# A change to a kernel

A Trainium2 kernel in raw Bass. Each change is traced through the code before it is run; then its result is given, and at the end why.

## The inputs

From the reference program:

~~~python
D_MODEL = 1024
BATCH = 1
SEQ = 1024
DEPTH = 1
MIX_WIDTH = D_MODEL
SB_HEADS = 8
SB_HEAD_DIM = 64
SB_WIDTH = SB_HEADS * SB_HEAD_DIM
SB_SCALE = SB_HEAD_DIM ** -0.5
MLA_HEADS = 4
QK_NOPE = 128
QK_ROPE = 64
V_DIM = 128
Q_LORA = 256
KV_LORA = 128
MLA_WIDTH = MLA_HEADS * V_DIM
MLA_SCALE = (QK_NOPE + QK_ROPE) ** -0.5
ROPE_BASE = 10000.0
IN_COLS = 3 * SB_WIDTH + Q_LORA + KV_LORA + QK_ROPE
D_FF = 4 * D_MODEL
BLOCK_Q = 128
NORM_EPS = 1e-6
_first_inputs = first_inputs
_narrow_inputs = first_inputs
MEM_LEN = 256
BRANCH_WIDTH = 512
N_BRANCHES = 5
GDN_HEADS = 4
GDN_HEAD_DIM = 128
GDN_CONV = 4
GDN_CHUNK = 64
CONF_WIDTH = 31
SWA_Q_HEADS = 8
SWA_KV_HEADS = 2
SWA_HEAD_DIM = 64
WINDOW = 128
REL_BUCKETS = 32
REL_MAX_DIST = 128
LRU_BLOCKS = 8
LRU_BLOCK_W = BRANCH_WIDTH // LRU_BLOCKS
LRU_CONV = 4
LRU_C = 8.0
XATTN_HEADS = 4
XATTN_HEAD_DIM = BRANCH_WIDTH // XATTN_HEADS
IN_COLS_2 = sum(SPLIT_SIZES)
_first_inputs_2 = second_inputs
def setup_inputs(seed=0):
    out = dict(first_inputs(seed))
    for name, value in second_inputs(seed + 1).items():
        if name != "x":
            out[name + "_2"] = value
    return out
def setup_inputs(seed=0):
    import zlib
    import numpy as np
    out = dict(_drawn_inputs(seed))
    spreads = {}
    factors = {'g_pre_2': 3.256,
     'g_post_2': 6.338,
     'b_in_2': 7.649,
     'a_log_2': 3.627,
     'a_dt_bias_2': 2.75,
     'a_norm_g_2': 26.596,
     'b_dw_b_2': 2.77,
     'b_ln_g_2': 29.917,
     'b_ln_b_2': 32.864,
     'c_sinks_2': 200.0,
     'rel_bias_2': 200.0,
     'd_conv_b_2': 62.376,
     'd_w_a_2': 64.0,
     'd_b_a_2': 64.0,
     'd_w_x_2': 64.0,
     'd_b_x_2': 42.896,
     'd_lambda_2': 56.408,
     'g_mem_2': 4.809,
     'd_conv_w_2': 8.0}
    for name, (base, spread) in spreads.items():
        noise = np.random.default_rng([zlib.crc32(name.encode()), seed]).standard_normal(out[name].shape)
        drawn = base * np.exp(spread * noise) if base else spread * noise
        out[name] = __import__('jax').numpy.asarray(drawn.astype(out[name].dtype))
    for name, factor in factors.items():
        out[name] = (out[name] * factor).astype(out[name].dtype)
    return out
~~~

## The kernel

This version passes the check below. Parts that the changes do not touch are left out, as marked.

~~~python
from collections import namedtuple
from contextlib import ExitStack, contextmanager
from math import pi
import numpy as np
import concourse.bass as bass
from concourse import mybir
F32 = mybir.dt.float32
I32 = mybir.dt.int32
F32R = mybir.dt.float32r
ALU = mybir.AluOpType
ACT = mybir.ActivationFunctionType
AX = mybir.AxisListType
P = 128
S = 1024
NB = S // P
D = 1024
DC = D // P
HALF = 512
QUARTER = S // 4
F_FF = 4 * D
SB_H, SB_D = 8, 64
MLA_H, NOPE, ROPE = 4, 128, 64
MLA_SCALE = float((NOPE + ROPE) ** -0.5)
Q_LORA, KV_LORA = 256, 128
MEM = 256
BW = 512
# ... lines 27 to 32 left out
C_ID = 0
# ... lines 34 to 37 left out
C_NGE = C_NONE + P
C_NCAUSAL = C_NGE + P
# ... lines 40 to 43 left out
C_LVL = C_QS + 8
# ... lines 45 to 60 left out
    half = ROPE // 2
# ... lines 62 to 81 left out
A_CONST = 0
A_PAR = A_CONST + C_W + -C_W % 8
A_SMALL = A_PAR + PAR_W + -PAR_W % 8
A_RES = A_SMALL + 80
A_SPLIT = A_RES + DC * S
A_WORK = A_SPLIT + 2 * DC * S
A_Y = A_WORK + 6 * S
# ... lines 89 to 92 left out
        self.hi, self.lo = hi, lo
    def __getitem__(self, key):
        return Split(self.hi[key], self.lo[key])
class Mem:
    def __init__(self, nc):
        self.nc = nc
        self.base = nc.sbuf_base + (-nc.sbuf_base) % 32
        self.ps = nc.alloc_psum_tensor("psum", [P, 8, HALF], F32)[:, :, :]
# ... lines 101 to 110 left out
        self.weights = Split(self.at("w_hi", A_WORK + 2 * S, F32R, 2, S), self.at("w_lo", A_WORK + 4 * S, F32R, 2, S))
    def at(self, name, column, dtype, *shape):
        t = self.nc.alloc_sbuf_tensor_at(f"{name}_{self.nc.next_id()}", [P] + list(shape), dtype,
                                         offset=self.base + 4 * column)
        return t[(slice(None),) * (len(shape) + 1)]
    def c(self, at, w=P):
        return self.const[:, at:at + w]
    def p(self, name, k=0, w=1):
        at = PAR[name][0] + k
# ... lines 120 to 138 left out
    at = nc.next_id()
# ... lines 140 to 145 left out
    pe.matmul(out, w.hi, x.hi, start=first, stop=False)
    pe.matmul(out, w.hi, x.lo, start=False, stop=False)
    return pe.matmul(out, w.lo, x.hi, start=False, stop=last)
def halves(v):
    return [v[:, h * HALF:(h + 1) * HALF] for h in range(2)]
# ... lines 151 to 159 left out
def woven(*lanes):
    due = [[next(lane), n, lane] for n, lane in enumerate(lanes)]
    while due:
        turn = min(due, key=lambda entry: (entry[0], entry[1]))
        at = next(turn[2], None)
        if at is None:
            due.remove(turn)
        else:
            turn[0] = at
class Rounds:
# ... lines 170 to 174 left out
        self.at = [start]
# ... lines 176 to 188 left out
    def steps(self, u):
        _, g, kb, c0 = self.rounds[u]
# ... lines 191 to 227 left out
def first_block(nc, m, d):
# ... lines 229 to 231 left out
    slots = [("in1", j) for j in range(N_IN1)] + [("qn", 0), ("qr", 0), ("kv", 0)]
    N_FRONT = len(slots)
# ... lines 234 to 236 left out
    N = 32
    def unit_at(j, h):
        return units.index((j, h))
    def latent_unit(n):
        return (("qn", n // 2, n % 2), ("qr", n // 2 - 4, n % 2), ("kn", n // 2 - 8, n % 2), ("vm", n - 24, 0))[n // 8]
# ... lines 242 to 244 left out
    qr = m.at("q_rope", A_RES, F32, 4, S)
    vm = m.at("v_latent", A_RES + 4 * S, F32, NB, BW)
    xn = m.split
    m.clear(top=A_SPLIT, end=A_WORK)
    normed_at = m.top
# ... lines 250 to 255 stand in the diff
        return kn_parts[h // 2][:, h % 2]
    m.clear(top=A_Y, end=A_T)
    sq, total, plain = m.take(2, HALF), m.take(2, HALF), m.take(2, HALF)
# ... lines 259 to 262 left out
    q, k, v = m.take(2, S), m.take(2, S), m.take(2, NB, P)
    soft, run, aw = m.take(3, 2, HALF), m.take(2, 2, HALF), m.take(2, 2, HALF)
    so_three = m.take(3, S)
    ao = Split(m.at("attended_hi", A_Y, F32R, DC, S), m.at("attended_lo", A_Y + DC * S, F32R, DC, S))
    m.clear(top=A_T)
    so_last, vt = m.take(S), m.take(S)
    T = MLA_H * NB
    rows_order = list(range(NB))
    def row_of(t):
        return rows_order[t // MLA_H]
    small = m.take(3, T)
    osum, first_sum, peak, gains = m.take(HALF), m.take(HALF), m.take(T, 2), m.take(DC)
    dg = m.at("diagonals", A_CONST + C_LVL + -C_LVL % 8, F32, 2, P)
    sums = (first_sum, osum)
    osq = [halves(vt)[h] for h in range(2)]
    nm, rs, ri = (small[:, j] for j in range(3))
    so = [so_three[:, j] for j in range(3)] + [so_last]
    mo = [kv_parts[0], kv_parts[1], mo_last, tab[:, 0]]
    lsq = [res[:, 0], res[:, 1]]
    lroot = res[:, 2]
    z_ps = [m.ps[:, 2 * s:2 * s + 2, :] for s in range(2)]
# ... lines 284 to 289 stand in the diff
    U, per_pair = plan.n, plan.per_pair
    T_LOW = pace(len(units)) + 2.0
# ... lines 292 to 303 stand in the diff
        return pace(unit_at(FRONT.index(("v", i)), 1) + 1) + 8.0
    hidden = Split(m.at("hidden_hi", A_Y, F32R, DC, S), m.at("hidden_lo", A_Y + DC * S, F32R, DC, S))
    square = m.at("hidden_plain", A_Y + DC * S, F32, DC, S)
    scaled_x = m.at("normed_plain", A_SPLIT + DC * S, F32, DC, S)
    resid = m.res
    tmp = m.at("relu", A_T + S, F32, 2, HALF)
    squares = m.at("squares", A_T, F32, 2, HALF)
# ... lines 311 to 314 left out
    n_ps, a_ps, b_ps = m.ps[:, 6], m.ps[:, 6], m.ps[:, 7]
    first_up = ff.index("up", 0, 0)
    last_down = (FF_PARTS - 1) * DC
    RING, TICK = 6, 5.5
    stream = Pace((0, step_at[T] + 1.0), (len(ff.units), step_at[T] + 1.0 + TICK * len(ff.units)))
# ... lines 320 to 329 left out
    with phase(nc, "params_in", "levels_in", "x_a", "x_b", "x_c", "x_d", "pos_in", "reduced", "sines", "signed", "tables_out",
# ... lines 331 to 361 left out
        def slot_due(n):
            if n - 2 < N_IN1:
                return pace(max(unit_at(n - 2, 0), unit_at(n - 2, 1)) + 1)
            if n - 2 < N_FRONT:
                return gemm_at + gemm_pace * {0: 8, 1: 16, 2: 32}[n - 2 - N_IN1]
            return stream(ff.done_at[n - 2 - N_FRONT])
# ... lines 368 to 373 left out
        def _(sp):
            def inputs():
# ... lines 376 to 380 left out
                for h in range(2):
                    yield -8.0 + 3.0 * h
                    cut = slice(h * HALF, (h + 1) * HALF)
# ... lines 384 to 398 left out
            def weights():
                for n, (kind, j) in enumerate(slots):
# ... lines 401 to 403 left out
                    to = raw[:, n % 2]
# ... lines 405 to 417 left out
            def stick():
                for i in range(SB_H // 2):
                    yield max(pair_ready(i) + 3.0, plan.at[(i - 1) * per_pair + 1] if i >= 2 else 0.0)
                    for what in ("q", "k"):
                        r = turn(FRONT.index((what, i)))
                        sp.wait_ge(stored[r % 3], 16 * (stores_before(r) + 1))
                    sp.wait_ge(v_out, 16 * (i + 1))
                    if i >= 2:
                        sp.wait_ge(av_done, (i - 1) * per_pair)
                    to = staged[i % 2]
                    sp.dma_start(q[:, i % 2], d["in1"][i]).then_inc(to, 16)
                    sp.dma_start(k[:, i % 2], d["in1"][i + SB_H // 2]).then_inc(to, 16)
                    sp.dma_start(v[:, i % 2], d["v_sb"][i]).then_inc(to, 16)
# ... lines 431 to 446 left out
            def residual():
                for h in range(2):
                    cut = slice(h * HALF, (h + 1) * HALF)
# ... lines 450 to 460 left out
            def spill():
                for h in range(2):
                    cut = slice(h * HALF, (h + 1) * HALF)
# ... lines 464 to 471 left out
        def _(pe):
            def norm():
                for j in range(DC):
                    yield t_norm1[0] - 6.0 + j
                    if j == 0:
                        pe.wait_ge(params_in, 32)
                    pe.wait_ge(squared, j + 1)
                    pe.matmul(l_ps, m.c(C_ONE), sq[:, j % 2], start=j == 0, stop=j == DC - 1).then_inc(gathered, 1)
                yield t_norm1[1] + 2.0
                pe.wait_ge(added, DC - 1)
                pe.wait_ge(logged, 1)
                pe.matmul(l_ps, m.c(C_ONE), total[:, 1], start=True, stop=True).then_inc(summed, 1)
            def gemm():
                for n, (j, h) in enumerate(units):
                    for kk in range(DC):
# ... lines 487 to 496 left out
                        cut = slice(kk * P, (kk + 1) * P)
# ... lines 498 to 517 left out
            def stick():
                for u in range(U + 2):
                    if u < U:
                        yield plan.time(u, 0.0)
                        scores_of(u)
                    if 1 <= u <= U:
                        yield plan.time(u, 0.05)
                        sums_of(u - 1)
                    if u >= 2:
                        yield plan.time(u, 0.1)
                        values_of(u - 2)
            def scores_of(u):
                i, g, kb, c0 = plan.rounds[u]
# ... lines 531 to 535 left out
                for e in range(2):
                    rows = slice(64 * e, 64 * e + 64)
                    mm = pe.matmul(z_ps[u % 2][:, e, c0:HALF], k[rows, s, kb * P:(kb + 1) * P],
                                   q[rows, s, g * HALF + c0:(g + 1) * HALF], start=True, stop=True, skip_group_check=True)
                if kb >= 4 * g:
                    for e in range(2):
                        mm = pe.matmul(z_ps[u % 2][:, e, c0:c0 + P], m.c(C_ID), m.c(C_NGE), start=False, stop=True,
                                       skip_group_check=True)
                mm.then_inc(z_done, 1)
            def sums_of(u):
                i, g, kb, c0 = plan.rounds[u]
                pe.wait_ge(sp_ready, u + 1)
                for e in range(2):
                    mm = pe.matmul(z_ps[u % 2][:, e, c0:HALF], m.c(C_NGEQ), soft[:, u % 3, e, c0:HALF], start=False, stop=True,
                                   skip_group_check=True)
# ... lines 551 to 557 left out
            def values_of(u):
                i, g, kb, c0 = plan.rounds[u]
# ... lines 560 to 566 left out
            def latent():
# ... lines 568 to 579 left out
                for n in range(N):
# ... lines 581 to 591 left out
                    if n >= 3:
                        pe.wait_ge(kept, n - 2)
                    out = m.ps[:, 5 + n % 3]
                    if kind in ("qn", "qr"):
                        for c in range(2):
                            at = slice((2 * j + c) * P, (2 * j + c + 1) * P)
                            hi, lo, source = ws.hi[:, s, at], ws.lo[:, s, at], normed[:, c]
                            pe.matmul(out, hi, halves(source.hi)[h], start=c == 0, stop=False)
                            pe.matmul(out, hi, halves(source.lo)[h], start=False, stop=False)
                            mm = pe.matmul(out, lo, halves(source.hi)[h], start=False, stop=c == 1)
                    elif kind == "kn":
                        at, source = slice(j * P, (j + 1) * P), normed[:, 2]
                        pe.matmul(out, ws.hi[:, s, at], halves(source.hi)[h], start=True, stop=False)
                        pe.matmul(out, ws.hi[:, s, at], halves(source.lo)[h], start=False, stop=False)
                        mm = pe.matmul(out, ws.lo[:, s, at], halves(source.hi)[h], start=False, stop=True)
# ... lines 607 to 655 stand in the diff
                    pe.wait_ge(out_added, 3 * n + 3)
                    if n == 0:
                        pe.wait_ge(o_kept, 2 * SB_H // 2)
                    if n >= 1:
                        pe.wait_ge(out_logged, n)
                    pe.matmul(out_ps(n), m.c(C_ONE), osum, start=True, stop=True).then_inc(out_summed, 1)
            def feed_units():
                for n, (kind, j, h, slot) in enumerate(ff.units):
                    source = {"o": ao, "up": xn, "down": hidden}[kind]
                    bank = m.ps[:, n % RING]
                    for kk in range(DC):
                        yield stream(n + kk / DC)
                        if kk == 0:
# ... lines 669 to 674 stand in the diff
                            if n == 5:
                                pe.wait_ge(t_low, T)
                            if n == DC:
                                pe.wait_ge(out_lo, 16)
# ... lines 679 to 690 left out
                        cut = slice(kk * P, (kk + 1) * P)
# ... lines 692 to 722 left out
        def _(act):
# ... lines 724 to 730 left out
            def norm():
                for h in range(2):
                    for j in range(DC):
                        yield t_norm1[h] - 8.0 + j
                        act.wait_ge(x_in[2 * h + j // 4], 16)
                        n = h * DC + j
                        if n >= DC + 2:
                            act.wait_ge(added, max(j - 2, 1))
                        elif n >= 2:
                            act.wait_ge(gathered, n - 1)
                        act.activation(sq[:, n % 2], halves(x[:, j])[h], ACT.Square).then_inc(squared, 1)
            def norm_roots():
                for h in range(2):
# ... lines 744 to 748 left out
                    act.activation(total[:, h], l_ps, ACT.Ln, bias=m.c(C_EPS, 1), scale=1.0 / D).then_inc(logged, 1)
                    act.wait_ge(logged, h + 1)
                    act.activation(total[:, h], total[:, h], ACT.Exp, scale=-0.5).then_inc(rooted, 1)
                    for j in range(DC):
                        yield t_norm1[h] + 6.0 + 1.2 * j
                        act.wait_ge(scaled, h * DC + j + 1)
                        act.activation(halves(xn.hi[:, j])[h], plain[:, j % 2], ACT.Copy).then_inc(hi_done, 1)
            def high(n):
# ... lines 757 to 766 stand in the diff
                    yield max(pace(n + 1) + 0.2, t_norm1[0] + 15.0 + 0.1 * n)
                    kind, i = FRONT[j]
                    act.wait_ge(unit_done, n + 1)
                    if n in (0, 2):
                        act.wait_ge(scaled, DC * (h + 1))
                    if kind == "low" and i < 3:
                        act.activation(halves(low[:, i])[h], gp[n % 2], ACT.Copy).then_inc(unit_kept, 1)
# ... lines 774 to 783 left out
                    act.activation(halves(res[:, r % 3])[h], gp[n % 2], ACT.Copy,
                                   scale=float(SB_D ** -0.5) if kind == "q" else 1.0).then_inc(unit_kept, 1)
# ... lines 786 to 799 left out
            def stick():
# ... lines 801 to 817 left out
            def latent():
# ... lines 819 to 841 left out
                act.activation(lroot, s_ps, ACT.Ln, bias=m.c(C_EPS, 1), scale=1.0 / KV_LORA).then_inc(lat_logged, 1)
                act.wait_ge(lat_logged, 2)
                act.activation(lroot, lroot, ACT.Exp, scale=-0.5).then_inc(lat_rooted, 1)
                yield T_LOW + 19.0
                act.wait_ge(lat_scaled, 3)
                act.activation(normed.hi[:, 2], low[:, 2], ACT.Copy).then_inc(lat_hi, 1)
                for n in range(N):
                    yield gemm_at + n * gemm_pace + 1.8
                    kind, j, h = latent_unit(n)
                    act.wait_ge(product_done, n + 1)
                    if n == 8:
                        act.wait_ge(lat_lo, 3)
                        act.wait_ge(k_rope, 1)
                    if n == 16:
                        act.wait_ge(product_done, 16)
                    if kind == "qn":
                        to = halves(qn[:, j])[h]
                    elif kind == "qr":
                        to = halves(qr[:, j])[h]
                    elif kind == "kn":
                        to = halves(kn(j))[h]
# ... lines 863 to 882 stand in the diff
                    for j in range(4):
                        yield t_out[n] + 0.7 * j
                        if kind == "sb":
                            act.wait_ge(o_kept, 2 * j + half + 1)
                        else:
                            act.wait_ge(l_kept, T // 2 * (n - 1))
# ... lines 889 to 892 left out
                        act.activation(osq[j % 2], halves(source[j])[half], ACT.Square).then_inc(out_squared, 1)
                    yield t_out[n] + 4.6
                    act.wait_ge(out_summed, n + 1)
                    act.activation(osum, out_ps(n), ACT.Ln, bias=m.c(C_EPS, 1), scale=1.0 / BW).then_inc(out_logged, 1)
                    act.wait_ge(out_logged, n + 1)
                    act.activation(osum, osum, ACT.Exp, scale=-0.5).then_inc(out_rooted, 1)
                    for j in range(4):
                        yield t_out[n] + 7.0 + 0.8 * j
                        act.wait_ge(out_scaled, 4 * n + j + 1)
                        if n == 0 and j == 0:
                            act.wait_ge(av_done, U)
                        act.activation(halves(ao.hi[:, 4 * (kind == "mla") + j])[half], halves(source[j])[half], ACT.Copy).then_inc(out_hi, 1)
# ... lines 905 to 949 left out
            def last_roots():
                for h in range(2):
# ... lines 952 to 960 left out
                    act.activation(both_roots, root, ACT.Exp, scale=-1.0).then_inc(fin_inverse, 1)
                    act.wait_ge(fin_inverse, h + 1)
                    act.activation(root, root, ACT.Exp, scale=-0.5).then_inc(fin_rooted, 1)
                    yield d_end[h] + 7.8
                    act.wait_ge(pre_sum, h + 1)
                    act.activation(both_roots, both_roots, ACT.Ln, bias=m.c(C_EPS, 1), scale=1.0 / D).then_inc(pre_logged, 1)
                    act.wait_ge(pre_logged, h + 1)
                    act.activation(both_roots, both_roots, ACT.Exp, scale=-0.5).then_inc(pre_rooted, 1)
                    for j in range(DC):
                        yield d_end[h] + 10.8 + calm[h] * j
                        act.wait_ge(u_scaled, h * DC + j + 1)
                        act.activation(halves(xn.hi[:, j])[h], halves(scaled_x[:, j])[h], ACT.Copy).then_inc(u_hi, 1)
            woven(norm(), norm_roots(), tables(), stick(), latent(), outputs(), values(), gemm(), hidden_units(), mlp_sums(), mlp_roots(), last_sums(), last_roots(), weights())
        @block.gpsimd
        def _(pool):
            def norm():
                for h in range(2):
                    for j in range(1, DC, 2):
                        yield t_norm1[h] + 6.7 + 1.2 * j
                        pool.wait_ge(hi_done, h * DC + j + 1)
                        pool.tensor_tensor(halves(xn.lo[:, j])[h], plain[:, j % 2], halves(xn.hi[:, j])[h].bitcast(F32),
# ... lines 982 to 991 stand in the diff
                    if plan.steps(u) == 0:
                        continue
                    yield plan.time(u, 0.75)
                    i, g, kb, c0 = plan.rounds[u]
# ... lines 996 to 999 left out
                    if plan.begins(u):
                        pool.tensor_copy(new[:, :, c0:HALF], part[:, :, c0:HALF]).then_inc(sum_ready, 1)
                        continue
                    c1 = plan.rounds[u - 1][3]
                    pool.wait_ge(sum_ready, plan.sums(u - 1))
# ... lines 1005 to 1010 stand in the diff
                        yield o_end[h] + 6.7 + 1.1 * j
                        pool.wait_ge(mlp_hi, h * DC + j + 1)
                        pool.tensor_tensor(halves(xn.lo[:, j])[h], halves(scaled_x[:, j])[h], halves(xn.hi[:, j])[h].bitcast(F32),
                                           ALU.subtract).then_inc(mlp_odd, 1)
                for h in range(2):
                    for j in range(1, DC, 2):
                        yield d_end[h] + 11.5 + calm[h] * j
# ... lines 1018 to 1024 stand in the diff
                count = 0
                def step(ins):
# ... lines 1027 to 1037 left out
                for j, shift in enumerate((0.25, 0.0)):
# ... lines 1039 to 1052 left out
            def norm():
                for j in range(1, DC):
                    yield t_norm1[1] - 7.0 + j
                    dve.wait_ge(squared, DC + j + 1)
                    if j >= 2:
                        dve.wait_ge(added, j - 1)
                    dve.tensor_tensor(total[:, 1], sq[:, 0] if j == 1 else total[:, 1], sq[:, j % 2], ALU.add).then_inc(added, 1)
# ... lines 1060 to 1077 left out
            def stick():
                for u in range(U):
                    i, g, kb, c0 = plan.rounds[u]
# ... lines 1081 to 1095 left out
            def keep(u):
                i, g, kb, c0 = plan.rounds[u]
                dve.wait_ge(av_done, u + 1)
                dve.tensor_copy(so[i][:, g * HALF:(g + 1) * HALF], o_ps).then_inc(o_kept, 1)
            def latent():
# ... lines 1101 to 1109 left out
                dve.tensor_tensor(kr, kr, low[:, 4], ALU.add).then_inc(k_rope, 1)
# ... lines 1111 to 1115 left out
                for c in range(2):
                    dve.wait_ge(lat_hi, c + 1)
                    dve.tensor_tensor(normed.lo[:, c], low[:, c], normed.hi[:, c].bitcast(F32), ALU.subtract).then_inc(lat_lo, 1)
# ... lines 1119 to 1123 left out
                dve.tensor_tensor(normed.lo[:, 2], low[:, 2], normed.hi[:, 2].bitcast(F32), ALU.subtract).then_inc(lat_lo, 1)
                yield gemm_at + 16 * gemm_pace + 2.0
                dve.wait_ge(kept, 16)
                for j in range(2):
                    dve.tensor_tensor(qr[:, j], qr[:, j], tab[:, 0], ALU.mult).then_inc(q_turned, 1)
                    dve.tensor_tensor(qr[:, 2 + j], qr[:, 2 + j], tab[:, 1], ALU.mult).then_inc(q_turned, 1)
                yield gemm_at + 22 * gemm_pace
# ... lines 1131 to 1174 stand in the diff
                    for j in range(1, 4):
                        yield t_out[n] + 0.7 * j + 0.8
                        dve.wait_ge(out_squared, 4 * n + j + 1)
                        if j >= 2:
                            dve.wait_ge(out_added, 3 * n + j - 1)
                        elif n >= 1:
                            dve.wait_ge(out_scaled, 4 * n)
                        dve.tensor_tensor(osum, osq[0] if j == 1 else osum, osq[j % 2], ALU.add).then_inc(out_added, 1)
                    for j in range(4):
                        yield t_out[n] + 6.2 + 0.8 * j
# ... lines 1185 to 1198 stand in the diff
                for n, (kind, j, h, _) in enumerate(ff.units):
                    if kind == "up":
                        continue
# ... lines 1202 to 1206 left out
                    dve.tensor_tensor(part, m.ps[:, n % RING], part, ALU.add).then_inc(joined, 1)
            def hidden_units():
                for n, (kind, j, h, _) in enumerate(ff.units):
# ... lines 1210 to 1218 left out
                    dve.tensor_tensor(halves(hidden.lo[:, j % DC])[h], part, halves(hidden.hi[:, j % DC])[h].bitcast(F32),
                                      ALU.subtract).then_inc(h_lo, 1)
# ... lines 1221 to 1284 left out
def wide(column):
    return column.unsqueeze(2).to_broadcast([P, 4, P])
# ... lines 1287 to 1320 left out
    def index(self, kind, tile, half=1):
# ... lines 1322 to 1377 left out
    rows = m.take(2, 3, BW)
    at, attn, qd, inv_t = m.take(2, BW), m.take(2, BW), m.take(2, BW), m.take(2, BW)
# ... lines 1380 to 1383 left out
    bias, mem_k, mem_v = m.take(8, 2 * P), m.take(BT, MEM), m.take(MEM // P, BW)
    wq, wk, wv, wvt = m.take(2, BT, P), m.take(2, 2, 2 * P), m.take(2, 2 * P), m.take(2, 2, P)
    sc, pt, wy = m.take(2, 4, 2 * P), m.take(2, 2, BW), m.take(2, BW)
    mx, nm, rs, ri, dk, es = (m.take(2, 4) for _ in range(6))
    cy, csq, croot = m.take(BT, S), m.take(2, S), m.take(S)
    gp = [m.ps[:, n] for n in range(2)]
    pb, ib, sb = [m.ps[:, n] for n in (2, 3)], [m.ps[:, n] for n in (4, 5)], [m.ps[:, n] for n in (6, 7)]
# ... lines 1391 to 1395 left out
    U = 3 * NB
# ... lines 1397 to 1454 left out
            def weights():
                for n, (kind, j) in enumerate(st.slots):
                    yield pace(max(st.done_at[n - 2], 0)) if n >= 2 else -10.0 + n
                    if n >= 2:
                        sp.wait_ge(w_lo, n - 1)
                    to = raw[:, n % 2]
                    if kind == "in2":
                        sp.dma_start(to, d["w_in2"][j]).then_inc(landed[n % 2], 16)
                    else:
                        sp.dma_start(to, d["w_gate"][j]).then_inc(landed[n % 2], 16)
# ... lines 1465 to 2384 left out
        self.slots, self.units, self.starts, self.at, self.tick = [], [], [], 0.0, tick
# ... lines 2386 to 2413 left out
def merge_phase(nc, m, d):
    st = Merge(5.5)
    N, RING = len(st.units), 6
# ... lines 2417 to 2448 left out
        def slot_due(n):
            return st.end(st.done_at[n - 2] - 1) if n >= 2 else -4.0 + n
# ... lines 2451 to 2499 left out
            def outputs():
                for h in range(2):
                    for j in range(DC):
                        yield out_end[h] + 7.0 + (2.0 if h == 0 else 1.0) * j
                        dve_count = h * sum(not by_pool(i) for i in range(DC)) + sum(not by_pool(i) for i in range(j + 1))
                        pool_count = h * sum(by_pool(i) for i in range(DC)) + sum(by_pool(i) for i in range(j + 1))
                        if by_pool(j):
                            sp.wait_ge(done_pool, pool_count)
                        else:
                            sp.wait_ge(done_dve, dve_count)
                        sp.dma_start(d["out"][j * P:(j + 1) * P, h * HALF:(h + 1) * HALF], halves(out[:, j])[h]).then_inc(all_out, 16)
                sp.wait_ge(all_out, 16 * 2 * DC)
# ... lines 2512 to 2546 left out
            def norm():
                for h in range(2):
                    yield out_end[h] + 3.0
                    pe.wait_ge(gathered, (DC - 1) * (h + 1))
                    if h:
                        pe.wait_ge(logged, 1)
                    pe.matmul(n_sum, m.c(C_ONE), total[:, h], start=True, stop=True).then_inc(summed, 1)
# ... lines 2554 to 2557 left out
            def weights():
                for n in range(2, len(st.slots)):
                    yield slot_due(n) + 0.1
                    act.wait_ge(landed[n % 2], 16 * (n // 2))
                    act.wait_ge(unit_done, st.done_at[n - 2])
                    run(ws.hi[:, n % 2], raw[:, n % 2], ACT.Copy).then_inc(w_hi, 1)
# ... lines 2564 to 2606 left out
            def outputs():
                for h in range(2):
                    for j in range(DC):
                        n = st.index("out", j, h)
                        yield st.end(n) + 0.2
                        act.wait_ge(unit_done, n + 1)
                        run(halves(out[:, j])[h], m.ps[:, n % RING], ACT.Copy).then_inc(out_kept, 1)
                        q = h * DC + j
                        if q >= 2:
                            act.wait_ge(gathered, (q - 2) // DC * (DC - 1) + max((q - 2) % DC, 1))
                        act.wait_ge(out_kept, q + 1)
                        run(sq[:, j % 2], halves(out[:, j])[h], ACT.Square).then_inc(squared, 1)
# ... lines 2619 to 2628 left out
            def weights():
                for n in range(2, len(st.slots)):
                    yield slot_due(n) + 1.3
                    pool.wait_ge(w_hi, n - 1)
                    pool.tensor_tensor(ws.lo[:, n % 2], raw[:, n % 2], ws.hi[:, n % 2].bitcast(F32), ALU.subtract).then_inc(w_lo, 1)
            def outputs():
                for h in range(2):
                    for j in range(DC):
                        if not by_pool(j):
                            continue
                        yield out_end[h] + 6.0 + (2.0 if h == 0 else 0.7) * (j + 1)
                        q = h * DC + j
                        part = halves(out[:, j])[h]
                        pool.wait_ge(scaled, q + 1)
                        pool.wait_ge(res_in[q % 4], 16 * (q // 4 + 1))
                        pool.tensor_tensor(part, part, halves(res[:, j])[h], ALU.add).then_inc(done_pool, 1)
# ... lines 2645 to 2745 left out
    kr = w_in[:, 1920:1984]
    qb = w_qb.reshape(Q_LORA, MLA_H, NOPE + ROPE)
    qr = qb[:, :, NOPE:].reshape(Q_LORA, MLA_H * ROPE)
# ... lines 2749 to 2827 left out
~~~

## The check

Each version is built for the chip and then run in the instruction-level simulator with its race detector on. The run must end, and the outputs must be finite and agree with the reference within bounds. A version can fail by a data race, a semaphore race, a deadlock, NaN or inf, wrong values, a read of memory that it has not written, or a refusal by the build. The simulator fills memory that was never written with NaN and refuses most reads of bytes that still belong to an earlier tile.

## Change 1, to the kernel above

~~~diff
--- before.py
+++ after.py
@@ -250,6 +250,8 @@
     normed = m.take_split("low", 3, S)
     tab, qn, kr, pr, pt = m.take(2, S), m.take(4, S), m.take(S), m.take(S), m.take(S)
     mo_last = m.take(S)
+    pr_even, pt_even = m.at("probs_even", A_WORK + 2 * S, F32, S), m.at("turned_even", A_WORK + 4 * S, F32, S)
+    prs, pts = (pr_even, pr), (pt_even, pt)
     kn_parts = m.at("k_low", normed_at, F32, 2, S), m.at("k_high", normed_at + 3 * S, F32, 2, S)
     kv_parts = m.at("o_a", normed_at + 2 * S, F32, S), m.at("o_b", normed_at + 5 * S, F32, S)
     def kn(h):
@@ -284,6 +286,7 @@
     o_ps = m.ps[:, 4]
     gp = [m.ps[:, 5], m.ps[:, 6]]
     s_ps = m.ps[:, 5:7, :].rearrange("p a f -> p (a f)")
+    z_first = m.ps[:, 0:2, :].rearrange("p a f -> p (a f)")
     l_ps = m.ps[:, 7]
     pace = Pace((0, 25.0), (2, 37.0), (4, 52.0), (len(units), 235.0))
     plan = Rounds(104.0, 9.0)
@@ -292,12 +295,19 @@
     gemm_at, gemm_pace = T_LOW + 24.0, 2.0
     step_at = [gemm_at + N * gemm_pace + 3.0]
     for t in range(T + 2):
-        step_at.append(step_at[-1] + 5.6 + 4.4 * (row_of(min(t, T - 1)) + 1) / NB)
+        narrow = (plan.at[U] + 2.0 - step_at[0]) / (T // 2)
+        step_at.append(step_at[-1] + (narrow if t < T // 2 else 0.7 + 0.76 * (row_of(min(t, T - 1)) + 1)))
     t_norm1 = (18.0, 27.0)
-    t_out = [plan.at[U] + 20.0, plan.at[U] + 29.0, max(plan.at[U] + 38.0, step_at[T // 2 + 1]), step_at[T] + 3.0]
+    t_out = [plan.at[U] + 12.0, plan.at[U] + 26.0, plan.at[U] + 40.0, step_at[T + 2]]
+    def in_step(t, share):
+        return step_at[t] + share * (step_at[t + 1] - step_at[t])
     OUT = [("sb", 0), ("sb", 1), ("mla", 0), ("mla", 1)]
     def out_ps(n):
         return m.ps[:, 7] if n == 3 else o_ps
+    def scores(t):
+        if row_of(t) < HALF // P:
+            return m.ps[:, 5 + t % 2]
+        return s_ps if t % 2 else z_first
     def wide(t):
         return sum(row_of(v) >= HALF // P for v in range(t + 1))
     def pair_ready(i):
@@ -607,49 +617,56 @@
                     else:
                         mm = three_passes(pe, out, normed[:, 2, j * P:(j + 1) * P], ws[:, s, HALF:S], True, True)
                     mm.then_inc(product_done, 1)
-                for t in range(T + 1):
+                for t in range(T + 2):
                     if t < T:
                         yield step_at[t]
-                        b, h = row_of(t), t % MLA_H
-                        if t == 0:
-                            pe.wait_ge(kept, N)
-                            pe.wait_ge(q_rope, 2)
-                            pe.wait_ge(k_rope, 1)
-                        else:
-                            pe.wait_ge(t_low, t)
-                            if wide(t - 1):
-                                pe.wait_ge(t_high, wide(t - 1))
-                        n = (b + 1) * P
-                        rows = slice(64 * (h % 2), 64 * (h % 2) + 64)
-                        for c in range(0, n, HALF):
-                            w = min(HALF, n - c)
-                            pe.matmul(s_ps[:, c:c + w], qn[:, h, b * P:(b + 1) * P], kn(h)[:, c:c + w], start=True, stop=False)
-                            mm = pe.matmul(s_ps[:, c:c + w], qr[rows, h // 2, b * P:(b + 1) * P], kr[rows, c:c + w],
-                                           start=False, stop=True)
-                            if c + w < n:
-                                mm.then_inc(s_first, 1)
-                        mm = pe.matmul(s_ps[:, b * P:(b + 1) * P], m.c(C_ID), m.c(C_NCAUSAL), start=False, stop=True,
-                                       skip_group_check=True)
-                        mm.then_inc(s_done, 1)
-                    if t >= 1:
-                        yield step_at[t] + 0.1
+                        scores_of_step(t)
+                    if 1 <= t <= T:
+                        yield in_step(t, 0.4)
                         w = t - 1
-                        pe.wait_ge(t_low, t)
+                        pe.wait_ge(p_ready, w + 1)
+                        for kb in range(row_of(w) + 1):
+                            cut = slice(kb * P, (kb + 1) * P)
+                            mm = pe.transpose(scores(w)[:, cut], prs[w % 2][:, cut], m.c(C_ID))
+                        mm.then_inc(t_done, 1)
+                    if t >= 2:
+                        yield in_step(t, 0.6)
+                        w = t - 2
+                        pe.wait_ge(t_low, w + 1)
                         if wide(w):
                             pe.wait_ge(t_high, wide(w))
                         pe.wait_ge(l_kept, w)
                         pe.wait_ge(diagonal, w + 1)
                         pe.matmul(l_ps[:, P:2 * P], m.c(C_ONE), dg[:, w % 2], start=True, stop=True)
                         for kb in range(row_of(w) + 1):
-                            mm = pe.matmul(l_ps[:, 0:P], vm[:, kb, w % MLA_H * P:(w % MLA_H + 1) * P], pt[:, kb * P:(kb + 1) * P],
+                            mm = pe.matmul(l_ps[:, 0:P], vm[:, kb, w % MLA_H * P:(w % MLA_H + 1) * P], pts[w % 2][:, kb * P:(kb + 1) * P],
                                            start=(kb == 0), stop=(kb == row_of(w)))
                         mm.then_inc(l_done, 1)
-                    if t < T:
-                        yield step_at[t] + 0.6 * (step_at[t + 1] - step_at[t])
-                        pe.wait_ge(p_ready, t + 1)
-                        for kb in range(b + 1):
-                            mm = pe.transpose(s_ps[:, kb * P:(kb + 1) * P], pr[:, kb * P:(kb + 1) * P], m.c(C_ID))
-                        mm.then_inc(t_done, 1)
+            def scores_of_step(t):
+                b, h = row_of(t), t % MLA_H
+                n = (b + 1) * P
+                if t == 0:
+                    pe.wait_ge(kept, N)
+                    pe.wait_ge(q_rope, 2)
+                    pe.wait_ge(k_rope, 1)
+                if t >= 2:
+                    pe.wait_ge(t_low, t - 1)
+                    if wide(t - 2):
+                        pe.wait_ge(t_high, wide(t - 2))
+                if t == T // 2:
+                    pe.wait_ge(a_ready, U)
+                if t == T // 2 + 1:
+                    pe.wait_ge(t_low, t - 1)
+                rows, to = slice(64 * (h % 2), 64 * (h % 2) + 64), scores(t)
+                for c in range(0, n, HALF):
+                    w = min(HALF, n - c)
+                    pe.matmul(to[:, c:c + w], qn[:, h, b * P:(b + 1) * P], kn(h)[:, c:c + w], start=True, stop=False)
+                    mm = pe.matmul(to[:, c:c + w], qr[rows, h // 2, b * P:(b + 1) * P], kr[rows, c:c + w],
+                                   start=False, stop=True)
+                    if c + w < n:
+                        mm.then_inc(s_first, 1)
+                mm = pe.matmul(to[:, b * P:(b + 1) * P], m.c(C_ID), m.c(C_NCAUSAL), start=False, stop=True, skip_group_check=True)
+                mm.then_inc(s_done, 1)
             def outputs():
                 for n in range(4):
                     yield t_out[n] + (3.5 if n < 3 else 9.0)
@@ -669,6 +686,9 @@
                             pe.wait_ge(w_lo, N_FRONT + slot + 1)
                             if n == 0:
                                 pe.wait_ge(out_lo, 12)
+                                pe.wait_ge(t_low, T - 1)
+                                pe.wait_ge(t_high, wide(T - 2))
+                            if n == 2:
                                 pe.wait_ge(a_ready, U)
                             if n == 4:
                                 pe.wait_ge(out_logged, 3)
@@ -757,10 +777,12 @@
                 act.wait_ge(landed[n % 2], 16 * (n // 2) + 16)
                 if n >= 2:
                     act.wait_ge(*slot_free(n))
+                if n == N_FRONT + 1:
+                    act.wait_ge(t_done, T - 1)
                 act.activation(ws.hi[:, n % 2], raw[:, n % 2], ACT.Copy).then_inc(w_hi, 1)
             def weights():
                 for n in range(len(slots)):
-                    yield slot_due(n) + (0.1 if n >= N_FRONT + 2 else 0.9) if n >= 2 else 0.1 * n
+                    yield step_at[T] + 4.0 if n == N_FRONT + 1 else slot_due(n) + (0.1 if n >= N_FRONT + 2 else 0.9) if n >= 2 else 0.1 * n
                     high(n)
             def gemm():
                 for n, (j, h) in enumerate(units):
@@ -863,20 +885,25 @@
                     else:
                         to = vm[:, j]
                     act.activation(to, m.ps[:, 5 + n % 3], ACT.Copy).then_inc(kept, 1)
-                for t in range(T):
-                    yield step_at[t] + 0.3 * (step_at[t + 1] - step_at[t])
-                    act.wait_ge(negated, t + 1)
-                    n = (row_of(t) + 1) * P
+                for t in range(T + 1):
                     if t >= 1:
-                        act.wait_ge(t_done, t)
-                    act.activation(pr[:, 0:n], s_ps[:, 0:n], ACT.Exp, bias=nm[:, t:t + 1],
-                                   scale=MLA_SCALE, accum_out=rs[:, t:t + 1]).then_inc(p_ready, 1)
-                    yield step_at[t] + 0.8 * (step_at[t + 1] - step_at[t])
-                    act.wait_ge(t_done, t + 1)
-                    if t >= 1:
-                        act.wait_ge(l_done, t)
-                    w = min(n, HALF)
-                    act.activation(pt[:, 0:w], s_ps[:, 0:w], ACT.Copy).then_inc(t_low, 1)
+                        yield in_step(t, 0.55)
+                        w = t - 1
+                        cols = min((row_of(w) + 1) * P, HALF)
+                        act.wait_ge(t_done, w + 1)
+                        if w >= 2:
+                            act.wait_ge(l_done, w - 1)
+                        act.activation(pts[w % 2][:, 0:cols], scores(w)[:, 0:cols], ACT.Copy).then_inc(t_low, 1)
+                    if t < T:
+                        yield in_step(t, 0.8)
+                        act.wait_ge(negated, t + 1)
+                        n = (row_of(t) + 1) * P
+                        if t >= 2:
+                            act.wait_ge(t_done, t - 1)
+                        if t == 0:
+                            act.wait_ge(product_done, N)
+                        act.activation(prs[t % 2][:, 0:n], scores(t)[:, 0:n], ACT.Exp, bias=nm[:, t:t + 1],
+                                       scale=MLA_SCALE, accum_out=rs[:, t:t + 1]).then_inc(p_ready, 1)
             def outputs():
                 for n, (kind, half) in enumerate(OUT):
                     source = so if kind == "sb" else mo
@@ -982,10 +1009,12 @@
                                            ALU.subtract).then_inc(lo_odd, 1)
             def weights():
                 for n in range(len(slots)):
-                    yield slot_due(n) + (1.3 if n >= N_FRONT + 2 else 2.0) if n >= 2 else 0.2 + 0.1 * n
+                    yield step_at[T] + 7.0 if n == N_FRONT + 1 else slot_due(n) + (1.3 if n >= N_FRONT + 2 else 2.0) if n >= 2 else 0.2 + 0.1 * n
                     pool.wait_ge(w_hi, n + 1)
                     if n >= 2:
                         pool.wait_ge(*slot_free(n))
+                    if n == N_FRONT + 1:
+                        pool.wait_ge(l_done, T - 1)
                     pool.tensor_tensor(ws.lo[:, n % 2], raw[:, n % 2], ws.hi[:, n % 2].bitcast(F32), ALU.subtract).then_inc(w_lo, 1)
             def stick():
                 for u in range(U):
@@ -1005,6 +1034,17 @@
                     pool.tensor_tensor(new[:, :, c1:HALF], old[:, :, c1:HALF], part[:, :, c1:HALF], ALU.add).then_inc(sum_ready, 1)
                     if c1 > c0:
                         pool.tensor_copy(new[:, :, c0:c1], part[:, :, c0:c1]).then_inc(sum_ready, 1)
+            def outputs():
+                for n, (kind, half) in enumerate(OUT):
+                    source = so if kind == "sb" else mo
+                    for j in range(4):
+                        yield t_out[n] + 9.5 + 1.3 * j
+                        to = 4 * (kind == "mla") + j
+                        pool.wait_ge(out_hi, 4 * n + j + 1)
+                        if n == 2 and j == 0:
+                            pool.wait_ge(out_lo, 2 * 4)
+                        pool.tensor_tensor(halves(ao.lo[:, to])[half], halves(source[j])[half], halves(ao.hi[:, to])[half].bitcast(F32),
+                                           ALU.subtract).then_inc(out_lo, 1)
             def mlp_low():
                 for h in range(2):
                     for j in range(1, DC, 2):
@@ -1018,7 +1058,7 @@
                         pool.wait_ge(u_hi, h * DC + j + 1)
                         pool.tensor_tensor(halves(xn.lo[:, j])[h], halves(scaled_x[:, j])[h], halves(xn.hi[:, j])[h].bitcast(F32),
                                            ALU.subtract).then_inc(u_odd, 1)
-            woven(norm(), stick(), mlp_low(), weights())
+            woven(norm(), stick(), outputs(), mlp_low(), weights())
         @block.vector
         def _(dve):
             def tables():
@@ -1131,44 +1171,49 @@
                 for j in range(2):
                     dve.wait_ge(q_turned, 2 * j + 2)
                     dve.tensor_tensor(qr[:, j], qr[:, j], qr[:, 2 + j], ALU.add).then_inc(q_rope, 1)
-                for t in range(T + 1):
+                for t in range(T + 2):
                     if t < T:
                         n = (row_of(t) + 1) * P
                         if n > HALF:
-                            yield step_at[t] + 0.12 * (step_at[t + 1] - step_at[t])
+                            yield in_step(t, 0.2)
                             dve.wait_ge(s_first, wide(t))
-                            dve.tensor_reduce(peak[:, t, 0:1], s_ps[:, 0:HALF], AX.X, ALU.max).then_inc(max_done, 1)
-                            yield step_at[t] + 0.22 * (step_at[t + 1] - step_at[t])
+                            dve.tensor_reduce(peak[:, t, 0:1], scores(t)[:, 0:HALF], AX.X, ALU.max).then_inc(max_done, 1)
+                            yield in_step(t, 0.4)
                             dve.wait_ge(s_done, t + 1)
-                            dve.tensor_reduce(peak[:, t, 1:2], s_ps[:, HALF:n], AX.X, ALU.max).then_inc(max_done, 1)
+                            dve.tensor_reduce(peak[:, t, 1:2], scores(t)[:, HALF:n], AX.X, ALU.max).then_inc(max_done, 1)
                             dve.wait_ge(max_done, t + 1 + wide(t))
                             dve.tensor_scalar(nm[:, t:t + 1], peak[:, t, 0:1], peak[:, t, 1:2], -MLA_SCALE, ALU.max, ALU.mult).then_inc(negated, 1)
                         else:
-                            yield step_at[t] + 0.22 * (step_at[t + 1] - step_at[t])
+                            yield in_step(t, 0.3)
                             dve.wait_ge(s_done, t + 1)
-                            dve.tensor_reduce(peak[:, t, 0:1], s_ps[:, 0:n], AX.X, ALU.max).then_inc(max_done, 1)
+                            dve.tensor_reduce(peak[:, t, 0:1], scores(t)[:, 0:n], AX.X, ALU.max).then_inc(max_done, 1)
                             dve.wait_ge(max_done, t + 1)
                             dve.tensor_scalar(nm[:, t:t + 1], peak[:, t, 0:1], -MLA_SCALE, None, ALU.mult).then_inc(negated, 1)
-                    if t >= 1:
-                        yield step_at[t] + 0.4 * (step_at[t + 1] - step_at[t])
+                    if 1 <= t <= T:
                         w = t - 1
+                        n = (row_of(w) + 1) * P
+                        if n > HALF:
+                            yield in_step(t, 0.55)
+                            dve.wait_ge(t_done, w + 1)
+                            if w >= 2:
+                                dve.wait_ge(l_done, w - 1)
+                            dve.tensor_copy(pts[w % 2][:, HALF:n], scores(w)[:, HALF:n]).then_inc(t_high, 1)
+                        yield in_step(t, 0.65)
+                        dve.wait_ge(p_ready, w + 1)
+                        dve.reciprocal(ri[:, w:w + 1], rs[:, w:w + 1]).then_inc(inverted, 1)
+                        if w >= 2:
+                            dve.wait_ge(l_done, w - 1)
+                        dve.wait_ge(inverted, w + 1)
+                        dve.tensor_scalar(dg[:, w % 2], m.c(C_ID), ri[:, w:w + 1], None, ALU.mult).then_inc(diagonal, 1)
+                    if t >= 2:
+                        yield in_step(t, 0.85)
+                        w = t - 2
                         b = row_of(w)
-                        dve.wait_ge(l_done, t)
+                        dve.wait_ge(l_done, w + 1)
                         to = mo[w % MLA_H][:, b * P:(b + 1) * P]
                         dve.tensor_copy(to, l_ps[:, 0:P]).then_inc(l_copied, 1)
-                        dve.wait_ge(l_copied, t)
+                        dve.wait_ge(l_copied, w + 1)
                         dve.tensor_tensor(to, to, l_ps[:, P:2 * P], ALU.mult).then_inc(l_kept, 1)
-                    if t < T:
-                        yield step_at[t] + 0.5 * (step_at[t + 1] - step_at[t])
-                        dve.wait_ge(p_ready, t + 1)
-                        dve.reciprocal(ri[:, t:t + 1], rs[:, t:t + 1]).then_inc(inverted, 1)
-                        dve.wait_ge(inverted, t + 1)
-                        dve.tensor_scalar(dg[:, t % 2], m.c(C_ID), ri[:, t:t + 1], None, ALU.mult).then_inc(diagonal, 1)
-                        if n > HALF:
-                            yield step_at[t] + 0.8 * (step_at[t + 1] - step_at[t])
-                            dve.wait_ge(t_done, t + 1)
-                            dve.wait_ge(l_done, t)
-                            dve.tensor_copy(pt[:, HALF:n], s_ps[:, HALF:n]).then_inc(t_high, 1)
             def outputs():
                 for n, (kind, half) in enumerate(OUT):
                     source, gain = (so, m.p("sb_g", 0, 4)) if kind == "sb" else (mo, m.p("mla_g", 0, 4))
@@ -1185,14 +1230,6 @@
                         dve.wait_ge(out_rooted, n + 1)
                         part = halves(source[j])[half]
                         dve.scalar_tensor_tensor(part, part, gain[:, j:j + 1], osum, ALU.mult, ALU.mult).then_inc(out_scaled, 1)
-                    for j in range(4):
-                        yield t_out[n] + 9.5 + 0.8 * j
-                        to = 4 * (kind == "mla") + j
-                        dve.wait_ge(out_hi, 4 * n + j + 1)
-                        if n == 2 and j == 0:
-                            dve.wait_ge(out_lo, 2 * 4)
-                        dve.tensor_tensor(halves(ao.lo[:, to])[half], halves(source[j])[half], halves(ao.hi[:, to])[half].bitcast(F32),
-                                          ALU.subtract).then_inc(out_lo, 1)
             def adds():
                 yield stream(0)
                 dve.tensor_tensor(gains, m.p("final_g", 0, 8), m.p("pre_g", 0, 8), ALU.mult).then_inc(gains_ready, 1)
~~~

### Trace

1. The diff, hunk by hunk.
- Buffers: `pr_even` at `A_WORK + 2 * S`, `pt_even` at `A_WORK + 4 * S`; pairs `prs`, `pts` with the old `pr`, `pt`.
- `z_first` is banks 0-1. New `step_at`, `t_out`, `in_step`, `scores(t)`.
- PE: loop to T + 2; scores of t, transposes of t-1, values of t-2.
- PE feed: n==0 gains t_low and t_high waits; a_ready moves to n==2.
- ACT: slot `N_FRONT + 1` waits t_done and is delayed; attention loop skewed.
- Pool: slot `N_FRONT + 1` waits l_done; `outputs` lane takes the 16 `out_lo` subtractions from DVE.
- DVE: attention loop skewed; `out_lo` block removed.

2. Indices. T = 32 and row_of(t) = t//4. `step_at` starts with one entry and gains T+2 = 34, so its last index is 34. `in_step(33, ...)` reads 33 and 34, and `t_out[3]` reads 34. In range.

3. Banks of `scores`. For t = 0..15 the bank is 5 + t%2. For t = 16, 18, ..., 30 banks 0-1; for t = 17, ..., 31 banks 5-6.
At t=2 PE waits `t_low` 1, so ACT has copied step 0 out of bank 5. The DVE maximum and ACT Exp of step 0 precede through negated, p_ready and t_done.
At t=16, banks 0-1 were `z_ps[0]`, and `a_ready` U is awaited. At t=17 banks 5 and 6 held steps 14 and 15; `t_low` 16 covers both.
At t=18 `t_low` 17 and `t_high` wide(16)=1 cover step 16. At t=31 `t_low` 30 and wide(29)=14 cover step 29. No step writes a bank still being read. The lines that produce `a_ready` are left out, but the old feed used the same count to take bank 0.

4. Does DVE collide with PE inside a wide step? `s_first` fires on the last matmul of the first bank; the second half and the causal matmul (b>=4) write the second bank. The Trainium skill's PSUM page makes bank × quadrant the unit of collision, so DVE's read of the first bank is apart. Transposes wait `p_ready`, after Exp has read everything. ACT then reads the low bank and DVE the high one, both after `t_done`.

5. Bank 7. Values of w wait `l_kept` w, so both DVE reads of w-1 are over. At w=0 the earlier products were drained by `kept` N at t=0. `start=True` on the second group clears bits only; the diagonal product's data in columns P:2P is complete and stays, as the PSUM page says.

6. Double buffers. Exp(t) writes `prs[t%2]` after `t_done` t-1, which is the transposes of t-2. The copy of w into `pts[w%2]` waits `l_done` w-1, which is values of w-2, on ACT and on DVE. `dg[w%2]` waits the same. At w=0,1 nothing earlier of the loop owns them.

7. `pr_even` and `pt_even` are `w_hi[:, 0]` and `w_lo[:, 0]`, weight slot 0. Which weights share it? `slot_due` gives slot N_FRONT+1 the due time of the 32nd latent unit, so it replaces "kv", number N_FRONT-1. The guards sit on N_FRONT+1, so the design needs N_FRONT odd, that is N_IN1 even. Were N_FRONT even, slot N_FRONT's weights would be overwritten.

8. N_IN1's definition is left out. q, k and v give 4 blocks each. `low[:, 4]` would suggest 5 low blocks and 17 in all. But the copy is `if kind == "low" and i < 3`, with other handling for i = 3; five plain blocks would need no such split. 1984 input columns plus 64 rotated ones are exactly 16 blocks of 128, the last being kr and its rotation, spread over two rows of `low`. That gives N_IN1 = 16, N_FRONT = 19, "kv" = 18 in slot 0, 19 in slot 1, 20 in slot 0. This fits the guards, though it stays an inference.

9. With that parity: Exp(0) waits `product_done` N, so PE has read kv out of slot 0; `pt_even` is first written later on ACT. Slot 20's high write waits `t_done` 31, covering transposes of w=30, the last even step. Its low write waits `l_done` 31, covering values of w=30. Slot 19 lies in slot 1, untouched. F32 views over the F32R bytes are written by Exp and copy before PE reads them.

10. Does the delayed slot deadlock PE? Relative to step_at[32]: feed unit 0 at +1.0, transposes of 31 at 0.4 × 6.78 = +2.7, values of 30 at +4.07, feed unit 1 at about +6.5. PE issues t_done 31 and l_done 31 before unit 1 can wait for slot 20. ACT copies w=31 at +3.7, before its weight at +4.0. Pool waits at +7 for things already issued. Unit 0 waits `t_low` 31 and `t_high` 15, both issued in step 31.

11. Unit 0's `out_lo` 12: t_out[2] = plan.at[U]+40, PE's part at +43.5. Steps 16-31 take 4 × (2.8 + 0.76 × 26) = 90.2, so step_at[32] = plan.at[U]+92.2. The third output is well before it. It needs `l_kept` 16, given at in_step(17, 0.85), about plan.at[U]+10. Output 3 needs `l_kept` 32, given in step 33; t_out[3] follows at step_at[34]. Its `out_lo` 16 is awaited at unit 8, about +45, after PE's part near +22.6.

12. At the front: PE's t=16 lies at plan.at[U]+2, after `sums_of(U-1)` at `plan.time(U, 0.05)`. ACT waits for t_done 16 only at in_step(16, 0.55), about +4.5. The times of ACT's last `a_ready` are left out; a due time after that would be a cycle, but nothing printed shows one.

13. Feed banks: 0 and 1 are drained by t_low 31 and t_high 15; 2 and 3 by a_ready at n==2; 4 by out_logged 3; 5 by t_low 32 at n==5. PE itself waits t_high for w=31 in step 33, before later use of bank 6.

14. Pool's `outputs`: all operands are SBUF, legal as GpSimd cannot touch PSUM. Each waits `out_hi`, which ACT gives after `out_scaled`, so the source is final. ao.lo rows 5-7 overlay `so_three`; pool waits `out_lo` 8 before the mla rows, so every reader is done. ao.lo rows 0-4 overlay soft, run and aw; ACT's `av_done` U before the first high copy precedes out_hi. `out_lo` now has one incrementing engine.

15. Order in DVE: at t, the l copy at 0.85 waits l_done t-1, issued by PE at 0.6 after the diagonal of w = t-2, which DVE made in step t-1. No cycle.

16. Weighing: every bank and buffer reuse shown has its wait. The riskiest access is Exp(0)'s write into weight slot 0, closed by `act.wait_ge(product_done, N)` and the t_done and l_done waits on slot N_FRONT+1, provided N_FRONT is odd. Wrong parity would make a race between ACT's writes and the pool's weight split. The forecast is a pass.

Verdict before the run: it passes the check (chance of passing: 71 in 100).

### Result

The version passed the check. It also gave the right result on a Trainium2 chip.

## Why change 1 passed

A near version deadlocked:

~~~text
DeadlockException: Deadlock detected!
simulate(): machine quiescent with 23 timeline(s) still parked — deadlock:
  Core 0: ACT waits for DVE, DVE waits for ACT.
  Core 0: ACT is stuck at I-7685 (EventSemaphore, just before kernel.py:920): l_kept_167 (Sem173) is 31 and must be >= 32. DVE I-10059 (TensorTensor, kernel.py:1216) would add 1, but comes 7 instructions after I-10048, where DVE is stuck.
  Core 0: DVE is stuck a
~~~

From that version to this one:

~~~diff
--- before.py
+++ after.py
@@ -299,5 +299,5 @@
         step_at.append(step_at[-1] + (narrow if t < T // 2 else 0.7 + 0.76 * (row_of(min(t, T - 1)) + 1)))
     t_norm1 = (18.0, 27.0)
-    t_out = [plan.at[U] + 12.0, plan.at[U] + 26.0, plan.at[U] + 40.0, step_at[T] + 10.0]
+    t_out = [plan.at[U] + 12.0, plan.at[U] + 26.0, plan.at[U] + 40.0, step_at[T + 2]]
     def in_step(t, share):
         return step_at[t] + share * (step_at[t + 1] - step_at[t])
~~~

The easiest place to break is the order in which DVE's woven lanes are issued near the end. ACT starts the fourth output with `act.wait_ge(l_kept, T // 2 * (n - 1))`, which is 32 at n = 3. DVE supplies the 32nd `l_kept` for w = 31 at `in_step(33, 0.85)`. With steps of 0.7 + 0.76 × 8 = 6.78, that is `step_at[T]` + 12.54. DVE's own output lane first waits `out_squared` 14, due at `t_out[3]` + 1.5.

The printed `step_at[T + 2]` equals `step_at[T]` + 13.56, so that wait falls at + 15.06, behind the last `l_kept`. The near version's `step_at[T] + 10.0` puts it at + 11.5, ahead. ACT then produces no square before `l_kept` 32, and DVE cannot reach that increment past its wait.

The message agrees: `l_kept` is 31, and the DVE increment comes 7 instructions after the one where DVE is stuck. It is cut off before naming DVE's wait; `out_squared` is the likely one. The deciding rule comes from the code, where `woven` fixes each queue by due time, and from the PSUM page, by which VectorE and ScalarE queues are strict FIFO. The reported chip run also gave the right result.

The trace in hindsight. The forecast was right. Step 11 decided it: "`l_kept` 32, given in step 33; t_out[3] follows at step_at[34]". It is terse; it does not spell out DVE's `out_squared` wait, due 2.52 after that increment, and step 16 ranked another access as riskiest.



Step 8 inferred N_IN1 = 16 from `low` and the column count, and steps 9 and 16 lean on it. Step 12 left ACT's last `a_ready` times open, and step 14's overlays assume that the left-out lines start the allocation at `A_Y`. The pass shows that none of these led to a failure, without printing the values.

To carry over. When a change moves work to a later step of a pipeline woven by due times, recompute the due time of the last increment and compare it with every wait on the same engine's queue that leads, through another engine, back to that increment.
